# A change to a kernel

A Trainium2 kernel in raw Bass. Each change is traced through the code before it is run; then its result is given, and at the end why.

## The inputs

From the reference program:

~~~python
D_MODEL = 1024
BATCH = 1
SEQ = 512
DEPTH = 2
GRID_W = 64
CTX_LEN = 256
N_HEADS = 8
QK_NOPE = 64
QK_ROPE = 32
V_HEAD = 64
Q_LORA = 384
KV_LORA = 256
W_ATTN_IN = Q_LORA + KV_LORA + QK_ROPE
ATTN_SCALE = 1.0 / math.sqrt(QK_NOPE + QK_ROPE)
Q_BLOCK = 128
ROPE_THETA = 10000.0
FOURIER_GROUPS = 6
FOURIER_GROUP_W = 64
W_FOURIER = FOURIER_GROUPS * FOURIER_GROUP_W
SSM_GROUP_W = 16
SSM_GROUPS = 24
SSM_STATE = 64
W_SSM = SSM_GROUPS * SSM_GROUP_W
W_IN = W_ATTN_IN + W_FOURIER + W_SSM
N_BRANCH = 3
D_FF = 4 * D_MODEL
EPS = 1e-6
kernel_name = "hybrid_mla_fnet_s5_prefix_block"
~~~

The reference program's inputs, by name, type and shape:

~~~text
x: float32 [1, 512, 1024]
c: float32 [1, 1024]
ctx: float32 [1, 256, 1024]
c_ctx: float32 [1024]
ada_w: float32 [2, 1024, 6144]
ada_b: float32 [2, 6144]
ln1: float32 [2, 1024]
ln2: float32 [2, 1024]
w_in: float32 [2, 1024, 1440]
q_norm: float32 [2, 384]
w_uq: float32 [2, 384, 768]
kv_norm: float32 [2, 256]
w_ukv: float32 [2, 256, 1024]
ssm_a_re: float32 [2, 2, 24, 64]
ssm_a_im: float32 [2, 2, 24, 64]
ssm_log_step: float32 [2, 2, 24]
ssm_b_re: float32 [2, 2, 24, 64, 16]
ssm_b_im: float32 [2, 2, 24, 64, 16]
ssm_c_re: float32 [2, 2, 24, 16, 64]
ssm_c_im: float32 [2, 2, 24, 16, 64]
ssm_d: float32 [2, 384]
w_glu: float32 [2, 384, 384]
b_glu: float32 [2, 384]
w_br_attn: float32 [2, 512, 1024]
w_br_fourier: float32 [2, 384, 1024]
w_br_ssm: float32 [2, 384, 1024]
w_gate: float32 [2, 1024, 3072]
b_gate: float32 [2, 3072]
w_out: float32 [2, 1024, 1024]
w_mlp1: float32 [2, 1024, 4096]
w_mlp2: float32 [2, 4096, 1024]
final_norm: float32 [1024]
~~~

## The kernel

This version passes the check below. Parts that the changes do not touch are left out, as marked.

~~~python
from contextlib import ExitStack
import numpy as np
import concourse.bass as bass
from concourse import mybir
F32 = mybir.dt.float32
F32R = mybir.dt.float32r
ALU = mybir.AluOpType
ACT = mybir.ActivationFunctionType
AXX = mybir.AxisListType.X
P = 128
D = 1024
KD = D // P
# ... lines 13 to 34 left out
OUTS = BRANCHES + N_BRANCH
MLP = OUTS + N_OUT
N_TILES = MLP + QUARTERS * 16
ENDS = (2, 5, 9)
TURN = (0, 3, 1, 2)
def slots(l):
    before, between = 16, 5
    gates = [("gate", k) for k in range(1, N_GATES)]
    return (gates[:before - 1] + [("y", i) for i in range(3)] + gates[before - 1:before - 1 + between]
            + [("glu", o) for o in range(3)] + gates[before - 1 + between:-1]
            + [("key", 0), ("query", 0), ("query", 1), gates[-1]])
RAW_SLOTS, W_SLOTS = 2, 4
# ... lines 47 to 55 stand in the diff
MLP_ADA, MLP_IN, MLP_OUT = 3, 24, 40
FIRST_STORES = {13: (("out", 0), ("out", 1)), 14: (("out", 2),),
                15: (("kernel", 0), ("kernel", 1), ("out", 3), ("out", 4)),
                16: (("kernel", 2), ("kernel", 3), ("out", 5)), 17: (("kernel", 4), ("kernel", 5))}
IN_PAIRS = ((0, 1, 2, 0, 1, 2, 0, 1, 2, 0, 1, 0), (0, 1, 2, 0, 1, 2, 0, 1, 2, 3, 0, 1))
FIRST_GATE = (1, 3)
def gate_tile(k):
    return GATES + k + (k == N_GATES - 1)
def pair_tile(h2):
    return GATES + N_GATES + h2 - (h2 == 0)
def ada_tile(row, k):
    return (k // 4) * 8 + 4 * row + k % 4 if row < 2 else row * KD + k
EARLY = tuple(np.cumsum([0, 2 * KD, 4 * GROUPS, DEPTH * ADA_TILES, DEPTH * 2 * KD, P]).tolist())
class Signal:
    def __init__(self, sem, book):
        self.sem, self.book, self.new = sem, book, {}
        self.n, self.body, self.first = 0, None, 0
    def mark(self, key, by=1):
# ... lines 74 to 76 left out
    def at(self, key, turn=0):
        n, body = self.book.get(key, (1, None))
        if body is not None:
            n = turn * self.book["loop", body] + n
        return n
    def start_loop(self, name):
        self.body, self.first = name, self.n
    def end_loop(self, turns):
        k = self.n - self.first
# ... lines 86 to 88 left out
def build(nc, A, out, book):
    ctx = ExitStack()
    with ctx:
        BASE = 1152
        EXTRA, CONST = BASE, BASE + 15744
        RING = CONST + 8640
        HREG = RING + (RAW_SLOTS + 2 * W_SLOTS) * KD * P * 4
        REST = HREG + 2 * KD * TOK * 4
        def at(name, off, shape, dt=F32):
            return nc.alloc_sbuf_tensor_at(name, shape, dt, offset=off)
# ... lines 99 to 135 left out
        hh = at("hh", HREG, [P, KD, TOK], F32R)
        hl = at("hl", HREG + KD * TOK * 4, [P, KD, TOK], F32R)
        def rest(name, off, shape, dt=F32):
            return at(name, REST + off, shape, dt)
# ... lines 140 to 146 left out
        gt = at("gt", EXTRA, [P, 3, TOK])
        gl = (at("gl0", EXTRA, [P, 3, TOK]), at("gl1", HREG + 36864, [P, 3, TOK]))
        odd = at("odd", EXTRA + 9216, [P, 3, HL + HC])
# ... lines 150 to 165 left out
        pts = (rest("pt0", 67584, [P, 2, TOK // P, 2 * P]), at("pt1", HREG + 36864, [P, 2, TOK // P, 2 * P]))
        vws = [at(f"vw{j}", EXTRA + 13312 + 1024 * j, [P, KKV, P]) for j in range(2)]
# ... lines 168 to 179 left out
        osh = at("osh", HREG, [P, 3, TOK], F32R)
        osl = at("osl", HREG + 9216, [P, 3, TOK], F32R)
        ofh = at("ofh", HREG + 18432, [P, 3, TOK], F32R)
        ofl = at("ofl", HREG + 27648, [P, 3, TOK], F32R)
# ... lines 184 to 206 left out
        L0.c_in = at("c_in0", EXTRA, [P, 2, GROUPS, GP])
        L0.bbz = at("bbz0", EXTRA + 9216, [P, 2, 2, GROUPS, GP])
        L0.bin = [rest(f"bin0{j}", o, [P, 2, SG, CH, GP]) for j, o in enumerate((67584, 71680, 39936, 44032))]
        L0.t_in = [rest("t_in00", 82944, [P, SG * CH * GP]), at("t_in01", EXTRA + 4096, [P, SG * CH * GP])]
        L0.cz = [rest(f"cz0{j}", o, [P, 2, SG, CH + 2, GP]) for j, o in enumerate((55296, 60416, 75776))]
        L0.t_out = [at(f"t_out0{j}", EXTRA + 4096 + 2560 * j, [P, SG * (CH + 2) * GP]) for j in range(2)]
# ... lines 213 to 217 left out
        L1.bin = [rest(f"bin1{j}", W + 5120 * j, [P, 2, SG, CH, GP]) for j in range(2)]
        L1.cz = [rest(f"cz1{j}", W + 5120 * j, [P, 2, SG, CH + 2, GP]) for j in range(2)]
        L1.t_in = [rest(f"t_in1{j}", W + 10240 + 2560 * j, [P, SG * CH * GP]) for j in range(2)]
        L1.t_out = [rest(f"t_out1{j}", W + 10240 + 2560 * j, [P, SG * (CH + 2) * GP]) for j in range(2)]
        L1.c_in = rest("c_in1", W + 15360, [P, 2, GROUPS, GP])
        L1.bbz = rest("bbz1", W + 18432, [P, 2, 2, GROUPS, GP])
        L1.vsb = rest("vsb1", W + 24576, [P, 2, 15 * GP])
        L1.p_out = at("p_out1", EXTRA + 8192, [P, CH + 2, 2, GROUPS])
        L1.p_in = at("p_in1", EXTRA + 10112, [P, CH, 2, GROUPS])
        binT = at("binT", EXTRA + 11648, [P, SG, 2, P])
        first_at = ([HREG + 4096 * j for j in (0, 1, 2, 6, 7, 8)] + [REST + 89088, REST + 93184]
                    + [HREG + 4096 * j for j in (3, 4, 5, 9, 10, 11)] + [REST + 105472, REST + 109568])
# ... lines 230 to 240 stand in the diff
        bin_d = dram("bin_d", (P, GROUPS * 2 * P))
        cout_d = dram("cout_d", (DEPTH, P, GROUPS * 2 * P))
        toep_d = dram("toep_d", (DEPTH, P, GROUPS, P))
        zs_d = dram("zs_d", (DEPTH, 3, P, TOK))
        y_d = (dram("y_d0", (GROUPS, GP, CH, NC)), dram("y_d1", (GROUPS, GP, CH, NCL)))
        g_d = (dram("g_d0", (N_GATES, P, TOK)), dram("g_d1", (N_GATES, P, LAT)))
        x_d = dram("x_d", (P, KD, TOK))
        signals = []
        def signal(name):
            signals.append(Signal(ctx.enter_context(nc.semaphore(name)), book.setdefault(name, {})))
            signals[-1].name = name
            return signals[-1]
        consts_in = signal("consts_in")
        early_in = signal("early_in")
        ada_used = signal("ada_used")
        ada_row = signal("ada_row")
        ada_turned = signal("ada_turned")
        ada_ready = signal("ada_ready")
        silu_ready = signal("silu_ready")
        w_turn = signal("w_turn")
# ... lines 261 to 267 stand in the diff
        prep_act = signal("prep_act")
        prep_dve = signal("prep_dve")
        prep_pe = signal("prep_pe")
        bin_stored = signal("bin_stored")
        c_stored = [signal(f"c_stored{j}") for j in range(3)]
        v_stored = [signal(f"v_stored{j}") for j in range(2)]
        x_part = [signal(f"x_part{j}") for j in range(4)]
        x_in = signal("x_in")
        x_spilled = signal("x_spilled")
        sq_ready = signal("sq_ready")
        sq_used = signal("sq_used")
        sq_summed = signal("sq_summed")
# ... lines 280 to 361 left out
        def product(pe, p, w, kts, xh, xl, n, first, last):
            ins = None
            for i, (kw, kx) in enumerate(kts):
                for j, (ww, xx) in enumerate(((whi, xh), (whi, xl), (wlo, xh))):
                    for a, b in spans(n):
                        ins = pe.matmul(ps[:, p % 4, a:b], ww[:, w % W_SLOTS, kw * P:(kw + 1) * P],
                                        xx[:, kx, a:b], start=(first and i == 0 and j == 0),
# ... lines 369 to 377 left out
                ins = pe.matmul(ps[:, p, a:b], whi[:, w % W_SLOTS, k * P:(k + 1) * P], hl[:, k, a:b],
                                start=False, stop=(k == KD - 1))
            return ins
        def product_step(pe, p, w, k, xh, xl, n):
            return product(pe, p, w, [(k, k)], xh, xl, n, k == 0, k == KD - 1)
        def mlp_pairs(l):
            return 3 if l == 0 else 4
        def mlp_first(l):
            return 2 if l == 0 else 3
        def pt_slot(l, h2, g):
            return ((TOK if l == 0 else LAT) // 256 * h2 + g + 1) % 2
        def wait_w(pe, t):
# ... lines 390 to 415 stand in the diff
                ins = pe.matmul(ps[:, norm_pair(key), a:b], ones[:, :], diag[:, a:b], start=True, stop=True)
            ins.then_inc(rstd_spread.sem, rstd_spread.mark(key))
        pick = ident[:, :].rearrange("p (j s) -> p j s", s=32)[:, :, 0:2]
        def ada_home(i):
            if i < ADA_FIRST:
                o = ps[:, 2, 512 * i:512 * i + 512]
                return o[:, 0:256], rows_first[:, i], o[:, 256:272]
            if i < ADA_MIXER:
                return ps[:, 3, 768:1024], rows_mixer[:, :], ps[:, 3, 768:784]
# ... lines 425 to 433 stand in the diff
            s -= 8 * ADA_FIRST
            if s < 8 * (ADA_MIXER - ADA_FIRST):
# ... lines 436 to 442 stand in the diff
            w, slot = ada_slot(s)
            pe.wait_ge(ada_full[slot].sem, ada_full[slot].at(s | 1 if s < 8 * ADA_FIRST else s))
            for j in range(4):
                ins = pe.matmul(sums[32 * j:32 * j + 32], svec[:, u, :], w[:, 256 * j:256 * j + 256],
                                start=(u == 0), stop=(u == 7))
            ins.then_inc(ada_used.sem, ada_used.mark(s))
        def pe_turn(pe, i):
            _, rows, o = ada_home(i)
            o = o.rearrange("p (q j c) -> p q j c", q=2, c=2)
            pe.wait_ge(ada_row.sem, ada_row.at(i))
            for q in range(2):
                ins = pe.matmul(o[:, q], rows[:, q * P:(q + 1) * P], pick, start=True, stop=True, skip_group_check=True)
            ins.then_inc(ada_turned.sem, ada_turned.mark(i))
# ... lines 456 to 463 stand in the diff
            o = ada_home(i)[2].rearrange("p (q j c) -> p q j c", q=2, c=2)
            dve.wait_ge(ada_turned.sem, ada_turned.at(i))
            dve.tensor_tensor(ada[:, l, 8 * b:8 * b + 8, :].rearrange("p (j q) c -> p q j c", q=2), o,
                              ada_b[:, l, 8 * b:8 * b + 8].rearrange("p (j q) -> p q j", q=2).unsqueeze(3).to_broadcast(
                                  [P, 2, 4, 2]), ALU.add).then_inc(ada_ready.sem, ada_ready.mark(i))
            dve.wait_ge(ada_ready.sem, ada_ready.at(i))
        def dve_gain(dve, l, w, k0, k1):
            r0 = ada_tile((1, 4)[w], k0)
            dve.scalar_tensor_tensor(gain[:, l, w, k0:k1], ada[:, l, r0:r0 + k1 - k0, :], 1.0,
                                     ln[:, l, w, k0:k1].unsqueeze(2).to_broadcast([P, k1 - k0, 2]),
                                     ALU.add, ALU.mult).then_inc(ada_ready.sem, ada_ready.mark(("gain", l, w, k0)))
            dve.wait_ge(ada_ready.sem, ada_ready.at(("gain", l, w, k0)))
# ... lines 476 to 520 left out
        def act_kernels(act, l, c):
            u = c % 2
            act.wait_ge(prep_pe.sem, prep_pe.at((l, "v", c)))
            if c >= 2:
                act.wait_ge(v_stored[u].sem, v_stored[u].at((l, c - 2)))
            act.copy(s5[l].vsb[:, u, :], kernel_bank(l, c)).then_inc(prep_act.sem, prep_act.mark((l, "v", c)))
        def store_outputs(sp, l, c):
            u = c % len(s5[l].cz)
            sp.wait_ge(prep_dve.sem, prep_dve.at((l, "out", c)))
            sp.dma_start(cout_d[l].rearrange("p (r g s) -> p r g s", r=2, g=GROUPS)[:, :, SG * c:SG * c + SG, :],
                         s5[l].cz[u][:, :, :, 1:CH + 1, :].rearrange("p r g a b -> p r g (a b)")).then_inc(
                             c_stored[u].sem, c_stored[u].mark((l, c), 16))
        def store_kernels(sp, l, c):
            u = c % 2
            sp.wait_ge(prep_act.sem, prep_act.at((l, "v", c)))
            for j in range(SG):
                v = s5[l].vsb[32 * j:32 * j + GP, u, 0:P]
                window = bass.AP(v.tensor, v.offset, [v.ap[0], (GP, CH), (1, P)])
                sp.dma_start(toep_d[l].rearrange("(r p) g f -> p r g f", p=GP)[:, :, SG * c + j, :], window).then_inc(
                    v_stored[u].sem, v_stored[u].mark((l, c), 16))
# ... lines 541 to 560 left out
        def pe_layer(pe, l):
# ... lines 562 to 600 left out
            if l == 0:
                for k, steps in ((0, range(8, 11)), (1, range(11, 14))):
                    first_tiles(range(2), k)
                    for s in steps:
                        pe_ada(pe, s)
# ... lines 606 to 608 left out
                pe_ada(pe, 14)
                pe_ada(pe, 15)
# ... lines 611 to 613 left out
                pe_turn(pe, 1)
                for k in range(3, KD):
                    first_tiles(range(2), k)
                pe.wait_ge(ada_ready.sem, ada_ready.at(1))
# ... lines 618 to 649 left out
                pe_kernels(pe, 0, 4)
                pe_kernels(pe, 0, 5)
                pe.wait_ge(us_in.sem, us_in.at((0, CH - 1)))
                pe.wait_ge(in_act.sem, in_act.at((0, 8)))
                chunk_inputs(0)
                pe.wait_ge(prep_act.sem, prep_act.at((0, "v", 5)))
                for q in range(1, 6):
                    chunk_inputs(q)
                pe.wait_ge(in_act.sem, in_act.at((0, 10)))
                tile(GATES, FIRST_GATE[0])
                pe.wait_ge(bu_act.sem, bu_act.at((0, 5)))
                pe.wait_ge(bu_dve.sem, bu_dve.at((0, 5)))
# ... lines 662 to 668 stand in the diff
                pe.wait_ge(in_dve.sem, in_dve.at((l, 1)))
                tile(4, 1)
                pe.wait_ge(in_dve.sem, in_dve.at((l, 2)))
                tile(5, 2)
                pe.wait_ge(in_act.sem, in_act.at((l, 3)))
# ... lines 674 to 680 stand in the diff
                    chunk_inputs(q)
                pe.wait_ge(sn_root.sem, sn_root.at((l, 1)))
                tile(6, 0)
                pe.wait_ge(bu_act.sem, bu_act.at((l, 5)))
                pe.wait_ge(bu_dve.sem, bu_dve.at((l, 5)))
                pe.wait_ge(in_act.sem, in_act.at((l, 4)))
                tile(7, 1)
                tile(8, 2)
                tile(9, 3)
                pe.wait_ge(in_act.sem, in_act.at((l, 6)))
                tile(10, 0)
                pe.wait_ge(in_act.sem, in_act.at((l, 7)))
# ... lines 693 to 699 left out
            blocks = range(n // P)
            for b in blocks:
# ... lines 702 to 709 left out
            pe.wait_ge(fr_pq.sem, fr_pq.at((l, len(blocks) - 1)))
# ... lines 711 to 721 left out
            def project(p, h2, block, xs, m, first, last):
                w = (t0 + pair_tile(h2)) % W_SLOTS
                hi, lo = (v[:, w, block * P:block * P + P] for v in (whi, wlo))
                for i, (ww, xx) in enumerate(((hi, xs[0]), (hi, xs[1]), (lo, xs[0]))):
                    for a, b in spans(m):
                        ins = pe.matmul(ps[:, p, a:b], ww, xx[:, a:b], start=(first and i == 0), stop=(last and i == 2))
# ... lines 728 to 764 left out
            for s, (what, k) in enumerate(order):
# ... lines 766 to 799 left out
            def branch(seq):
# ... lines 801 to 811 left out
                first = ENDS[j] + 1 - len(xs)
                for i, (xh, xl, k) in enumerate(xs):
                    b = 10 * m + first + i
# ... lines 815 to 825 left out
            for h2 in range(4):
# ... lines 827 to 861 left out
                modulation = ADA_FIRST + h2 if l == 0 else None
# ... lines 863 to 867 left out
                for u, (j, b) in enumerate(units):
# ... lines 869 to 884 left out
                    if l == 0 and 2 <= u < 10:
                        if u == 2:
                            pe.wait_ge(v_act.sem, v_act.at((l, h2)))
                        if u % 2:
                            for s in (u - 3, u - 2):
                                pe_ada(pe, 8 * modulation + s)
# ... lines 891 to 894 left out
                if l == 0:
                    pe_turn(pe, modulation)
# ... lines 897 to 908 left out
                    ins = product_step(pe, m, w + m, k, mh, ml, n)
                    if k == KD - 1:
                        ins.then_inc(w_used.sem, w_used.mark(w + m))
            for m in range(3, N_OUT):
                wait_w(pe, w + m)
                pe.wait_ge(x_add.sem, x_add.at((l, m - 3)))
                product(pe, m % 3, w + m, full, mh, ml, n, True, True).then_inc(w_used.sem, w_used.mark(w + m))
            pe_norm(pe, (l, 2), n)
            pe.wait_ge(x_add.sem, x_add.at((l, KD - 1)))
            base = t0 + MLP
            early = mlp_first(l)
            for t in range(QUARTERS * 16):
# ... lines 921 to 929 stand in the diff
                        pe.wait_ge(relu_ready.sem, relu_ready.at((l, pq_, pm)))
                    else:
                        pe.wait_ge(x_add.sem, x_add.at((l, "mlp", pq_, pm - KD)))
                wait_w(pe, base + t)
                if t == early - 1:
                    for k in range(KD):
                        pe.wait_ge(hi_ready.sem, hi_ready.at((l, 2, k)))
                        for i in range(early):
                            high_step(pe, i, base + i, k, n)
                        pe.wait_ge(lo_ready.sem, lo_ready.at((l, 2, k)))
                        for i in range(early):
                            ins = low_step(pe, i, base + i, k, n)
# ... lines 942 to 948 stand in the diff
                elif m == KD:
                    for k in range(KD):
                        pe.wait_ge(midl_ready.sem, midl_ready.at((l, q, k)))
                        ins = product_step(pe, t % pairs, base + t, k, midh, midl, n)
                    ins.then_inc(w_used.sem, w_used.mark(base + t))
                elif m > KD:
                    product(pe, t % pairs, base + t, full, midh, midl, n, True, True).then_inc(
                        w_used.sem, w_used.mark(base + t))
# ... lines 957 to 963 stand in the diff
                    if MLP_IN <= t < MLP_IN + 2 * S5_PARTS:
                        pe_half(pe, 1, t - MLP_IN)
                    if t == MLP_OUT:
                        pe.wait_ge(prep_act.sem, prep_act.at((1, "bin", 2 * S5_PARTS - 1)))
                    if MLP_OUT <= t < MLP_OUT + 2 * S5_PARTS and (t - MLP_OUT) % 2 == 0:
                        pe_kernels(pe, 1, (t - MLP_OUT) // 2)
            if l == 0:
                pe.wait_ge(ada_ready.sem, ada_ready.at(ADA_MLP[-1]))
                pe.wait_ge(prep_act.sem, prep_act.at((1, "v", S5_PARTS - 1)))
            pe_norm(pe, (l + 1, 1), n)
        block = ctx.enter_context(nc.Block())
        @block.tensor
        def _(pe):
            pe.wait_ge(ones_ready.sem, ones_ready.at(1))
            pe.wait_ge(silu_ready.sem, silu_ready.at(0))
            for s in range(4):
                pe_ada(pe, s)
            pe_sums(pe, (0, 1), TOK)
            pe_ada(pe, 4)
            pe_ada(pe, 5)
            pe_spread(pe, (0, 1), TOK)
            pe_ada(pe, 6)
            pe_ada(pe, 7)
            pe_turn(pe, 0)
# ... lines 988 to 992 left out
        def _(sp):
            def load_ada(step):
                w, slot = ada_slot(step)
                sp.dma_start(w[:], A["ada_w"][step]).then_inc(ada_full[slot].sem, ada_full[slot].mark(step, 16))
            def load_w(t):
                if t >= RAW_SLOTS:
                    sp.wait_ge(w_split.sem, 2 * (t - RAW_SLOTS + 1))
                sp.dma_start(raw[:, t % RAW_SLOTS, :], w_main[t]).then_inc(raw_full[t % RAW_SLOTS].sem, 16)
            for j in range(4):
                sp.dma_start(x[:, 2 * j:2 * j + 2, :], A["x_t"][:, 2 * j:2 * j + 2, :]).then_inc(
                    x_part[j].sem, x_part[j].mark(0, 16))
            for step in range(KD // 2):
                load_ada(step)
            load_w(0)
            load_w(1)
            for step in range(KD // 2, 2 * KD):
                load_ada(step)
            for t in range(2, n_all):
                load_w(t)
                for what, c in FIRST_STORES.get(t, ()):
                    (store_outputs if what == "out" else store_kernels)(sp, 0, c)
                late = t - (MLP + MLP_OUT + 6)
                if 0 <= late < 2 * S5_PARTS and late % 2 == 0:
                    store_outputs(sp, 1, late // 2)
                    store_kernels(sp, 1, late // 2)
                if t == BRANCHES + RAW_SLOTS - 1:
                    for u in range(3):
                        sp.wait_ge(g_stored[u].sem, g_stored[u].at((0, N_GATES - 3 + u)))
                    sp.wait_ge(w_used.sem, w_used.at(gate_tile(N_GATES - 1)))
                    for step in range(8 * ADA_FIRST, 8 * ADA_MIXER):
                        if step >= 8 * ADA_FIRST + 3:
                            sp.wait_ge(ada_used.sem, ada_used.at(step - 3))
                        load_ada(step)
                ahead = t - W_SLOTS - RAW_SLOTS
                if ahead in (OUTS, N_TILES - 8, N_TILES + OUTS):
                    key = (1, 1) if ahead == N_TILES - 8 else (ahead // N_TILES, 2)
                    if key == (1, 1):
# ... lines 1030 to 1040 stand in the diff
        def _(pool):
            def split(t0, u, i):
                pool.wait_ge(raw_full[u % 2].sem, i * 32 + 16 * (u // 2 + 1))
                if t0:
                    pool.wait_ge(w_used.sem, i * 4 + (u - 3))
                pool.sem_inc(w_turn.sem, 1)
                pool.tensor_scalar(whi[:, u, :], raw[:, u % 2, :], 1.0, 0.0, ALU.mult, ALU.add).then_inc(
                    w_split.sem, 1)
                pool.wait_ge(w_split.sem, i * 8 + (2 * u + 1))
                pool.tensor_tensor(wlo[:, u, :], raw[:, u % 2, :], whi[:, u, :].bitcast(F32), ALU.subtract).then_inc(
                    w_split.sem, 1)
            for u in range(W_SLOTS):
# ... lines 1053 to 1066 left out
            act.activation(sqt[:, k % 2, 0:n], x[:, k, 0:n], ACT.Square).then_inc(
                sq_ready.sem, sq_ready.mark((key, k)))
        def act_squares(act, key, n):
            for k in range(KD):
                act_square(act, key, n, k)
        def act_root(act, key, n):
            act.wait_ge(sq_summed.sem, sq_summed.at(key))
            act.activation(root[:, 0:n // 64], ps[:, norm_pair(key), 0:n // 64], ACT.Sqrt, bias=eps_col[:, 0:1],
                           scale=1.0 / D).then_inc(rms_ready.sem, rms_ready.mark(key))
        def act_norm(act, l, w, n):
            if l or w == 2:
                act_squares(act, (l, w), n)
# ... lines 1079 to 1090 stand in the diff
            for s, (a, b) in enumerate(spans(n)):
                ins = act.activation(hh[:, k, a:b], nt[:, k % 2, a:b], ACT.Identity, bias=ada[:, l, at_, s:s + 1])
            ins.then_inc(hi_ready.sem, hi_ready.mark((l, w, k)))
        def act_layer(act, l):
            n, ncl = (TOK, NC) if l == 0 else (LAT, NCL)
            if l == 0:
                for k in range(KD // 2):
                    act_hi(act, 0, 1, TOK, k)
                act_rows(act, 1)
                for k in range(KD // 2, KD):
                    act_hi(act, 0, 1, TOK, k)
                for dst, name in ((b_gate, "b_gate"), (qkn, "qkn"), (b_glu, "b_glu"), (ssm_d, "ssm_d"),
                                  (fnorm, "fnorm"), (rope, "rope")):
                    act.dma_start(dst[:], A[name]).then_inc(consts_in.sem, consts_in.mark(0, 16))
                load_c(act, 0)
            else:
# ... lines 1107 to 1112 stand in the diff
                    act.wait_ge(c_stored[j].sem, c_stored[j].at((1, S5_PARTS - 2 + j)))
                    act.wait_ge(v_stored[j].sem, v_stored[j].at((1, S5_PARTS - 2 + j)))
                act.dma_start(bint[:].rearrange("p g r s -> p (g r s)"), bin_d).then_inc(
                    bint_in.sem, bint_in.mark(l, 16))
            def evacuate(i, dst, p):
                act.wait_ge(w_used.sem, w_used.at(l * N_TILES + i))
                m = TOK if i < 6 else n
                act.copy(dst[:, 0:m], pair(p, m)).then_inc(in_act.sem, in_act.mark((l, i)))
            def square(q, src, k, m):
                if k >= 2:
                    act.wait_ge(sn_used.sem, sn_used.at((l, q, k - 2)))
                act.activation(sq_s[:, k % 2, 0:m], src[:, k, 0:m], ACT.Square).then_inc(
# ... lines 1125 to 1161 left out
            if l == 0:
# ... lines 1163 to 1191 left out
                act.wait_ge(c_stored[2].sem, c_stored[2].at((0, 5)))
# ... lines 1193 to 1225 left out
            if l == 0:
                for j in range(3):
                    act.wait_ge(c_stored[j].sem, c_stored[j].at((0, S5_PARTS - 3 + j)))
                for j in range(2):
                    act.wait_ge(v_stored[j].sem, v_stored[j].at((0, S5_PARTS - 2 + j)))
# ... lines 1231 to 1302 left out
            y0, glu0 = order.index(("y", 0)), order.index(("glu", 0))
            for s, (what, k) in enumerate(order):
# ... lines 1305 to 1348 left out
            for h2 in range(4):
# ... lines 1350 to 1370 left out
                for u, (j, b) in enumerate(units):
# ... lines 1372 to 1388 left out
                    if l == 0 and u == 10:
                        act_rows(act, ADA_FIRST + h2)
                    if h2 == 3 and l and u == 1:
                        load_gates(0)
                if h2 == 3:
                    act.wait_ge(pv_done.sem, pv_done.at((l, 3, groups - 2)))
                    load_gates(1)
                    if l == 0:
                        act.wait_ge(ada_turned.sem, ada_turned.at(ADA_MIXER - 1))
# ... lines 1398 to 1411 left out
            for t in range(QUARTERS * 16):
# ... lines 1413 to 1422 left out
                if l == 0:
# ... lines 1424 to 1429 left out
                    step = t - MLP_ADA
                    if 0 <= step < MLP_STEPS and step % 8 == 7:
                        act_rows(act, ADA_MLP[step // 8])
                    if MLP_IN <= t < MLP_IN + 2 * S5_PARTS:
                        act_half(act, 1, t - MLP_IN)
                    if MLP_OUT <= t < MLP_OUT + 2 * S5_PARTS and (t - MLP_OUT) % 2 == 0:
# ... lines 1436 to 1444 left out
        def _(act):
# ... lines 1446 to 1463 left out
            act_rows(act, 0)
# ... lines 1465 to 1487 left out
        def dve_norm(dve, l, w, n, first=0, last=KD):
            def lo(k):
                dve.wait_ge(hi_ready.sem, hi_ready.at((l, w, k)))
                at_ = ada_tile(0 if w == 1 else 3, k)
                for s, (a, b) in enumerate(spans(n)):
# ... lines 1493 to 1496 left out
            for k in range(first, last):
                if k >= 2:
                    dve.wait_ge(lo_ready.sem, lo_ready.at((l, w, k - 2)))
                for s, (a, b) in enumerate(spans(n)):
# ... lines 1501 to 1503 left out
                if k > first:
# ... lines 1505 to 1517 left out
        def dve_layer(dve, l):
# ... lines 1519 to 1524 left out
            if l == 0:
                dve_norm(dve, 0, 1, TOK, 0, KD // 2)
                dve_ada(dve, 1)
# ... lines 1528 to 1533 left out
                table_rows(dve, 0)
                input_tables(dve, 0, 0)
                inputs(2)
                for c in range(1, S5_PARTS):
                    input_tables(dve, 0, c)
                dve.wait_ge(consts_in.sem, consts_in.at(0))
                dve.tensor_scalar(b_gate[:], b_gate[:], 0.5, None, ALU.mult).then_inc(
                    ada_ready.sem, ada_ready.mark("gate"))
                spread_inputs(dve, 0)
                for c in range(S5_PARTS):
                    output_tables(dve, 0, c)
                dve.wait_ge(c_stored[2].sem, c_stored[2].at((0, 5)))
# ... lines 1546 to 1552 stand in the diff
                dve.wait_ge(sn_root.sem, sn_root.at((l, q)))
                dve.reciprocal(rs[:, 0:m], rs[:, 0:m]).then_inc(rstd_ready.sem, rstd_ready.mark((l, "s", q)))
                dve.wait_ge(rstd_ready.sem, rstd_ready.at((l, "s", q)))
                for k in range(kts):
                    ins = dve.scalar_tensor_tensor(src[:, k, 0:m], src[:, k, 0:m], qkn[:, l, q * KQ + k:q * KQ + k + 1],
                                                   rs[:, 0:m], ALU.mult, ALU.mult)
                ins.then_inc(sn_scale.sem, sn_scale.mark((l, q)))
            for q in range(6):
                dve.wait_ge(bu_done.sem, bu_done.at((l, q)))
                for ri in range(2):
                    v = ps[64:128, 3 - q % 2 if l else 2 + q % 2, ri * 512:ri * 512 + 4 * NC].rearrange(
                        "p (g c) -> p g c", c=NC)
# ... lines 1565 to 1575 left out
            def steps_apart(first, last):
                for c in range(first, last):
# ... lines 1578 to 1586 left out
            def steps(first, last):
                if l:
                    steps_apart(first, last)
                    return
                for c in range(first, last):
# ... lines 1592 to 1612 left out
            if l == 0:
                steps(0, SCAN_FOLD[0])
            else:
                steps(0, SCAN_NORM)
                scale(1, zkv, rs_s, KKV, TOK)
                steps(SCAN_NORM, SCAN_SPLIT)
                scale(0, zq, rs_q, KQ, n)
                steps(SCAN_SPLIT, SCAN_FOLD[1])
# ... lines 1621 to 1623 left out
            if l == 0:
                steps(SCAN_FOLD[0], SCAN_LATE)
                scale(1, zkv, rs_s, KKV, TOK)
                scale(0, zq, rs_q, KQ, n)
                steps(SCAN_LATE, NC)
            else:
                steps(SCAN_FOLD[1], NC)
# ... lines 1631 to 1641 left out
            for i in range(3):
                dve.wait_ge(y_done.sem, y_done.at((l, i)))
                p = TURN[(order.index(("y", 0)) + i) % 4]
# ... lines 1645 to 1669 left out
            for h2 in range(4):
                for j in range(2):
# ... lines 1672 to 1677 left out
                    p = j if h2 else TURN[order.index(("query", j)) % 4]
# ... lines 1679 to 1692 left out
                for u, (j, b) in enumerate(units):
# ... lines 1694 to 1709 left out
                if l == 0:
                    dve_ada(dve, ADA_FIRST + h2)
# ... lines 1712 to 1747 left out
            def residual(m, p, row):
                for s, (a, b) in enumerate(spans(n)):
                    ins = dve.scalar_tensor_tensor(x[:, m, a:b], pair(p, n)[:, a:b],
                                                   ada[:, l, ada_tile(row, m), s:s + 1],
                                                   x[:, m, a:b], ALU.mult, ALU.add)
                return ins
            dve.wait_ge(x_in.sem, x_in.at(("out", l)))
            for m in range(KD):
                if m == KD - 1:
                    add_squares(dve, (l, 2), m - 1, n)
                dve.wait_ge(w_used.sem, w_used.at(l * N_TILES + OUTS + m))
                residual(m, m % 3, 2).then_inc(x_add.sem, x_add.mark((l, m)))
                if 0 < m < KD - 1:
                    add_squares(dve, (l, 2), m - 1, n)
            invert(dve, (l, 2), n)
# ... lines 1763 to 1769 stand in the diff
                if m < KD:
                    dve.wait_ge(relu_ready.sem, relu_ready.at((l, q, m)))
                    if m >= 2:
                        dve.wait_ge(midl_ready.sem, midl_ready.at((l, q, m - 2)))
                    dve.tensor_tensor(ms[:, m % 2, 0:n], mr[:, m % 2, 0:n], mr[:, m % 2, 0:n], ALU.mult).then_inc(
                        msq_ready.sem, msq_ready.mark((l, q, m)))
                    dve.wait_ge(msq_ready.sem, msq_ready.at((l, q, m)))
                    dve.wait_ge(midh_ready.sem, midh_ready.at((l, q, m)))
                    dve.tensor_tensor(midl[:, m, 0:n], ms[:, m % 2, 0:n], midh[:, m, 0:n].bitcast(F32),
                                      ALU.subtract).then_inc(midl_ready.sem, midl_ready.mark((l, q, m)))
                else:
                    m -= KD
                    if q == QUARTERS - 1 and m == KD - 1:
                        add_squares(dve, (l + 1, 1), m - 1, n)
                    dve.wait_ge(w_used.sem, w_used.at(base + t))
                    residual(m, t % mlp_pairs(l), 5).then_inc(x_add.sem, x_add.mark((l, "mlp", q, m)))
                    if q == QUARTERS - 1 and 0 < m < KD - 1:
                        add_squares(dve, (l + 1, 1), m - 1, n)
                if l == 0:
                    if KD <= t < KD + 5:
                        (coefficients, powers, inverses, input_weights, table_rows)[t - KD](dve, 1)
                    for c in range(S5_PARTS):
                        if t == MLP_IN - 2 + 2 * c:
                            input_tables(dve, 1, c)
                        if t == MLP_OUT - 2 + 2 * c:
                            if c == 0:
# ... lines 1796 to 1802 stand in the diff
                                dve_gain(dve, 1, w, k, k + KD // 2)
            dve.wait_ge(x_add.sem, x_add.at((l, "mlp", QUARTERS - 1, KD - 1)))
        def do(dve, ins, key):
            ins.then_inc(prep_dve.sem, prep_dve.mark(key))
            dve.wait_ge(prep_dve.sem, prep_dve.at(key))
        steps_done = [0]
        def tt(dve, o, a, b, op, key=None):
            steps_done[0] += 1
            do(dve, dve.tensor_tensor(o, a, b, op), key or ("step", steps_done[0]))
        def ts(dve, o, a, c1, c2, op1, op2=None):
            steps_done[0] += 1
            do(dve, dve.tensor_scalar(o, a, c1, c2, op1, op2) if op2 else dve.tensor_scalar(o, a, c1, c2, op1),
               ("step", steps_done[0]))
        def stt(dve, o, a, c, b, op1, op2, key=None):
            steps_done[0] += 1
            do(dve, dve.scalar_tensor_tensor(o, a, c, b, op1, op2), key or ("step", steps_done[0]))
# ... lines 1819 to 1920 left out
        def output_tables(dve, l, c):
            turns = len(s5[l].cz)
            u = c % turns
            if c == 0:
                dve.wait_ge(prep_c_loaded.sem, prep_c_loaded.at(l))
                if l:
                    dve.wait_ge(prep_pe.sem, prep_pe.at((l, "bin", 2 * S5_PARTS - 1)))
            if c >= turns:
                dve.wait_ge(prep_pe.sem, prep_pe.at((l, "v", c - turns)))
                dve.wait_ge(c_stored[u].sem, c_stored[u].at((l, c - turns)))
            wide(dve, s5[l].c_in, s5[l].p_out, SG * c, CH + 2, s5[l].cz[u], s5[l].t_out, True, (l, "out", c))
        @block.vector
        def _(dve):
# ... lines 1934 to 1945 left out
            dve_ada(dve, 0)
# ... lines 1947 to 1957 left out
def lay_out(inp):
# ... lines 1959 to 1969 left out
    aw = a["ada_w"].reshape(L, KD, P, ADA_TILES, P)[:, :, :, order].reshape(L, KD, P, ADA_BLOCKS, D)
    t["ada_w"] = f(aw.transpose(0, 3, 1, 2, 4).reshape(L * ADA_TILES, P, D))
# ... lines 1972 to 1978 left out
    for l in range(L):
# ... lines 1980 to 1999 left out
        main.append(br.reshape(P, N_BRANCH, D).transpose(1, 0, 2))
        main.append(tiles(a["w_out"][l]))
        w1, w2 = tiles(a["w_mlp1"][l]), tiles(a["w_mlp2"][l])
        for q in range(QUARTERS):
            main.append(w1[q * KD:(q + 1) * KD])
            main.append(w2[:, :, q * D:(q + 1) * D])
# ... lines 2006 to 2022 left out
        np.eye(P, dtype=np.float32))], 1))
# ... lines 2024 to 2043 left out
def kernel(**inputs):
# ... lines 2045 to 2055 left out
    return np.ascontiguousarray(y.transpose(2, 1, 0).reshape(1, LAT, D))
~~~

## The check

Each version is built for the chip and then run in the instruction-level simulator with its race detector on. The run must end, and the outputs must be finite and agree with the reference within bounds. A version can fail by a data race, a semaphore race, a deadlock, NaN or inf, wrong values, a read of memory that it has not written, or a refusal by the build. The simulator fills memory that was never written with NaN and refuses most reads of bytes that still belong to an earlier tile. The race detector takes semaphore waits and drains, with what follows from them, as order. Queue order serves between TensorE's matmuls and transposes, except in the row-tile case below; on another engine it does not order a compute instruction's write after an earlier compute instruction's read, whatever the distance. It also counts as data races, when nothing orders them, two engines on one PSUM bank and 32-partition quadrant, reads included; two matmuls from different row tiles of one tiling mode into one bank and quadrant; and two Pool instructions in which different Q7 cores both read or both write the same 16 partitions, the cores being counted from each operand's start partition. A wait on an engine's compute instruction covers its earlier compute instructions. Most reads of SBUF or PSUM bytes last written under another tensor's name are refused, padding included.

## Change 1, to the kernel above

~~~diff
--- before.py
+++ after.py
@@ -47,9 +47,10 @@
 ADA_TILES = 48
 ADA_BLOCKS = ADA_TILES // 8
 ADA_FIRST, ADA_MIXER = 2, ADA_BLOCKS
-ADA_GAPS = {(0, 2): 6, (1, 1): 8, (1, 2): 11}
-ADA_MLP = (7, 9, 10)
-ADA_ORDER = (*range(ADA_MIXER), 6, *ADA_MLP, 8, 11)
+ADA_GAPS = {(0, 2): (6, 7), (1, 1): (8, 9), (1, 2): (11,)}
+ADA_MLP = (10,)
+ADA_SPREAD = {(0, 2): (2, 7), (1, 1): (2, 7), (1, 2): (2, 5)}
+ADA_AFTER = {3: 2, 4: 3, 5: 4, 6: 5, 8: 5, 9: 7, 10: 6, 11: 8}
 MLP_STEPS = 8 * len(ADA_MLP)
 S5_PARTS = 6
 SG = GROUPS // S5_PARTS
@@ -230,11 +231,14 @@
         ada_first = [at(f"ada_first{j}", o, [P, D]) for j, o in enumerate(first_at)]
         ada_mixer = [at(f"ada_mixer{j}", o, [P, D]) for j, o in enumerate(
             [EXTRA + 4096 * j for j in range(3)])]
-        ada_gap = [at(f"ada_gap{j}", HREG + (6144 if j < 4 else 30720) + 4096 * (j % 4), [P, D]) for j in range(8)]
+        ada_gap = [at(f"ada_gap{j}", o, [P, D]) for j, o in enumerate(
+            [HREG + 6144 + 4096 * j for j in range(4)] + [HREG + 30720 + 4096 * j for j in range(4)]
+            + [REST + 86016 + 4096 * j for j in range(6)] + [EXTRA, EXTRA + 4096])]
         ada_mlp = [at(f"ada_mlp{j}", EXTRA + 4096 * j, [P, D]) for j in range(2)]
         rows_first = rest("rows_first", 7168, [P, 2, 256])
         rows_mixer = at("rows_mixer", EXTRA + 12288, [P, 256])
         rows_mlp = rest("rows_mlp", W + 26496, [P, 256])
+        rows_gap = at("rows_gap", EXTRA + 14336, [P, 256])
         ps = ctx.enter_context(nc.psum_tensor("ps", [P, 4, 1024], F32))
         def dram(name, shape):
             return nc.dram_tensor(name, shape, F32, kind="Internal").ap()
@@ -261,7 +265,7 @@
         w_split = signal("w_split")
         w_used = signal("w_used")
         ones_ready = signal("ones_ready")
-        ada_full = [signal(f"ada_full{u}") for u in range(8)]
+        ada_full = [signal(f"ada_full{u}") for u in range(16)]
         raw_full = [signal(f"raw_full{u}") for u in range(RAW_SLOTS)]
         prep_loaded = signal("prep_loaded")
         prep_c_loaded = signal("prep_c_loaded")
@@ -390,26 +394,28 @@
             pe.wait_ge(w_split.sem, 2 * (t + 1))
         def norm_pair(key):
             return 1 if key == (DEPTH, 1) else 3
-        def pe_sums(pe, key, n):
+        def pe_sums(pe, key, n, between=()):
             p = norm_pair(key)
             pe.wait_ge(sq_used.sem, sq_used.at((key, KD - 2)))
             for b in range(n // P):
                 pe.matmul(ps[:, p, 2 * b:2 * b + 2], sqa[:, b * P:b * P + P], ones[:, 0:2],
                           start=(b == 0), stop=False, skip_group_check=True)
+            for u in between:
+                pe_ada(pe, u)
             pe.wait_ge(sq_ready.sem, sq_ready.at((key, KD - 1)))
             for b in range(n // P):
                 ins = pe.matmul(ps[:, p, 2 * b:2 * b + 2], sqt[:, (KD - 1) % 2, b * P:b * P + P], ones[:, 0:2],
                                 start=False, stop=True, skip_group_check=True)
             ins.then_inc(sq_summed.sem, sq_summed.mark(key))
         def pe_norm(pe, key, n):
-            pe_sums(pe, key, n)
-            for u in range(4):
-                if key in ADA_GAPS:
-                    pe_ada(pe, 8 * ADA_GAPS[key] + u)
+            steps = [8 * i + u for i in ADA_GAPS.get(key, ()) for u in range(8)]
+            first, second = ADA_SPREAD.get(key, (0, 0))
+            pe_sums(pe, key, n, steps[:first])
+            for u in steps[first:second]:
+                pe_ada(pe, u)
             pe_spread(pe, key, n)
-            for u in range(4, 8):
-                if key in ADA_GAPS:
-                    pe_ada(pe, 8 * ADA_GAPS[key] + u)
+            for u in steps[second:]:
+                pe_ada(pe, u)
         def pe_spread(pe, key, n):
             pe.wait_ge(diag_ready.sem, diag_ready.at(key))
             for a, b in spans(n):
@@ -425,9 +431,13 @@
             c = 256 + 16 * (i - ADA_MIXER)
             if i in ADA_MLP:
                 return ps[:, 3, 0:256], rows_mlp[:, :], ps[:, 3, c:c + 16]
-            if i == ADA_GAPS[0, 2]:
-                return ps[:, 2, 0:256], rows_mlp[:, :], ps[:, 3, c:c + 16]
-            return ps[:, 2, 0:256] if i == ADA_GAPS[1, 1] else ps[:, 3, 512:768], rows_mixer[:, :], ps[:, 3, 768:784]
+            if i in ADA_GAPS[0, 2]:
+                return ((ps[:, 2, 0:256], rows_mlp[:, :], ps[:, 3, c:c + 16]) if i == ADA_GAPS[0, 2][0] else
+                        (ps[:, 2, 512:768], rows_gap[:, :], ps[:, 3, c:c + 16]))
+            if i in ADA_GAPS[1, 1]:
+                return ((ps[:, 2, 0:256], rows_mixer[:, :], ps[:, 3, 768:784]) if i == ADA_GAPS[1, 1][0] else
+                        (ps[:, 2, 512:768], rows_gap[:, :], ps[:, 3, 784:800]))
+            return ps[:, 3, 512:768], rows_mixer[:, :], ps[:, 3, 768:784]
         def ada_slot(s):
             if s < 8 * ADA_FIRST:
                 return ada_first[s], s // 2
@@ -436,7 +446,12 @@
                 return ada_mixer[s % 3], s % 3
             i = s // 8 + ADA_FIRST
             s %= 8
-            return (ada_mlp[s % 2], s % 2) if i in ADA_MLP else (ada_gap[s], s)
+            if i in ADA_MLP:
+                return ada_mlp[s % 2], s % 2
+            for blocks in ADA_GAPS.values():
+                if i in blocks:
+                    s += 8 * blocks.index(i)
+            return ada_gap[s], s
         def pe_ada(pe, s):
             i, u = divmod(s, 8)
             sums = ada_home(i)[0]
@@ -456,8 +471,8 @@
         def act_rows(act, i):
             sums, rows, _ = ada_home(i)
             act.wait_ge(ada_used.sem, ada_used.at(8 * i + 7))
-            if i > ADA_FIRST:
-                act.wait_ge(ada_turned.sem, ada_turned.at(ADA_ORDER[ADA_ORDER.index(i) - 1]))
+            if i in ADA_AFTER:
+                act.wait_ge(ada_turned.sem, ada_turned.at(ADA_AFTER[i]))
             act.copy(rows, sums).then_inc(ada_row.sem, ada_row.mark(i))
         def dve_ada(dve, i):
             l, b = divmod(i, ADA_BLOCKS)
@@ -662,7 +677,8 @@
             else:
                 for k in range(KD):
                     first_tiles(range(2), k)
-                pe_turn(pe, ADA_GAPS[1, 1])
+                for i in ADA_GAPS[1, 1]:
+                    pe_turn(pe, i)
                 tile(2, 2)
                 pe.wait_ge(in_dve.sem, in_dve.at((l, 0)))
                 tile(3, 0)
@@ -674,7 +690,7 @@
                 square_sums(1, KKV, TOK)
                 pe.wait_ge(us_in.sem, us_in.at((l, CH - 1)))
                 pe.wait_ge(bint_in.sem, bint_in.at(l))
-                pe.wait_ge(ada_ready.sem, ada_ready.at(ADA_GAPS[1, 1]))
+                pe.wait_ge(ada_ready.sem, ada_ready.at(ADA_GAPS[1, 1][-1]))
                 chunk_inputs(0)
                 pe.wait_ge(in_act.sem, in_act.at((l, 5)))
                 for q in range(1, 6):
@@ -921,9 +937,9 @@
                 q, m = divmod(t, 16)
                 pairs = mlp_pairs(l)
                 if l == 0 and t == 2:
-                    pe.wait_ge(ada_row.sem, ada_row.at(ADA_GAPS[0, 2]))
+                    pe.wait_ge(ada_row.sem, ada_row.at(ADA_GAPS[0, 2][-1]))
                 if l and t == 3:
-                    pe.wait_ge(ada_ready.sem, ada_ready.at(ADA_GAPS[1, 2]))
+                    pe.wait_ge(ada_ready.sem, ada_ready.at(ADA_GAPS[1, 2][0]))
                 if t >= pairs:
                     pq_, pm = divmod(t - pairs, 16)
                     if pm < KD:
@@ -942,7 +958,7 @@
                             if k == KD - 1:
                                 ins.then_inc(w_used.sem, w_used.mark(base + i))
                     if l:
-                        pe_turn(pe, ADA_GAPS[1, 2])
+                        pe_turn(pe, ADA_GAPS[1, 2][0])
                 elif t >= early and m < KD:
                     product(pe, t % pairs, base + t, full, hh, hl, n, True, True).then_inc(
                         w_used.sem, w_used.mark(base + t))
@@ -957,7 +973,8 @@
                 if l == 0:
                     step = t - MLP_ADA
                     if 0 <= step <= MLP_STEPS and step % 8 == 0:
-                        pe_turn(pe, (ADA_GAPS[0, 2], *ADA_MLP)[step // 8])
+                        for i in ADA_MLP[step // 8 - 1:step // 8] if step else ADA_GAPS[0, 2]:
+                            pe_turn(pe, i)
                     if 0 <= step < MLP_STEPS and step % 2:
                         for u in (step - 1, step):
                             pe_ada(pe, 8 * ADA_MLP[u // 8] + u % 8)
@@ -1030,11 +1047,18 @@
                         sp.wait_ge(w_used.sem, w_used.at(N_TILES - 9))
                     else:
                         sp.wait_ge(br_dve.sem, br_dve.at((key[0], KD - 1, 2)))
-                    for u in range(8):
-                        load_ada(8 * ADA_GAPS[key] + u)
+                    if key == (1, 1):
+                        for j in range(2):
+                            sp.wait_ge(c_stored[j].sem, c_stored[j].at((1, S5_PARTS - 2 + j)))
+                            sp.wait_ge(v_stored[j].sem, v_stored[j].at((1, S5_PARTS - 2 + j)))
+                    for i in ADA_GAPS[key]:
+                        for u in range(8):
+                            load_ada(8 * i + u)
                 step = t - (MLP + MLP_ADA + 2)
                 if t < N_TILES and 0 <= step < MLP_STEPS:
-                    if step >= 2:
+                    if step < 2:
+                        sp.wait_ge(ada_used.sem, ada_used.at(8 * ADA_GAPS[0, 2][-1] + 6 + step))
+                    else:
                         sp.wait_ge(ada_used.sem, ada_used.at(8 * ADA_MLP[(step - 2) // 8] + (step - 2) % 8))
                     load_ada(8 * ADA_MLP[step // 8] + step % 8)
         @block.gpsimd
@@ -1079,12 +1103,13 @@
                 act_root(act, (l, w), n)
             for k in range(KD):
                 if k == 2 and (l, w) in ADA_GAPS:
-                    act.wait_ge(ada_used.sem, ada_used.at(8 * ADA_GAPS[l, w] + 7))
+                    act.wait_ge(ada_used.sem, ada_used.at(8 * ADA_GAPS[l, w][0] + 7))
                 act_hi(act, l, w, n, k)
             if (l, w) == (1, 1):
                 act.wait_ge(bin_stored.sem, bin_stored.at(S5_PARTS - 1))
             if (l, w) in ADA_GAPS:
-                act_rows(act, ADA_GAPS[l, w])
+                for i in ADA_GAPS[l, w]:
+                    act_rows(act, i)
         def act_hi(act, l, w, n, k):
             at_ = ada_tile(0 if w == 1 else 3, k)
             act.wait_ge(nt_ready.sem, nt_ready.at((l, w, k)))
@@ -1107,6 +1132,7 @@
                 act_norm(act, l, 1, TOK)
             act.wait_ge(lo_ready.sem, lo_ready.at((l, 1, KD - 1)))
             if l == 1:
+                act.wait_ge(ada_turned.sem, ada_turned.at(ADA_GAPS[1, 1][-1]))
                 act.dma_start(x_d, x[:, :, :]).then_inc(x_spilled.sem, x_spilled.mark(l, 16))
                 act.wait_ge(x_spilled.sem, x_spilled.at(l))
                 for j in range(2):
@@ -1546,7 +1572,8 @@
             else:
                 invert(dve, (l, 1), TOK)
                 dve_norm(dve, l, 1, TOK)
-                dve_ada(dve, ADA_GAPS[1, 1])
+                for i in ADA_GAPS[1, 1]:
+                    dve_ada(dve, i)
                 for i in range(3):
                     inputs(i)
             def scale(q, src, rs, kts, m):
@@ -1763,7 +1790,7 @@
             dve_norm(dve, l, 2, n)
             dve.wait_ge(lo_ready.sem, lo_ready.at((l, 2, KD - 1)))
             if l:
-                dve_ada(dve, ADA_GAPS[1, 2])
+                dve_ada(dve, ADA_GAPS[1, 2][0])
             base = l * N_TILES + MLP
             for t in range(QUARTERS * 16):
                 q, m = divmod(t, 16)
@@ -1796,7 +1823,7 @@
                                 spread_inputs(dve, 1)
                             output_tables(dve, 1, c)
                     if t == MLP_ADA + MLP_STEPS + 2:
-                        for i in (ADA_GAPS[0, 2], *ADA_MLP):
+                        for i in (*ADA_GAPS[0, 2], *ADA_MLP):
                             dve_ada(dve, i)
                         for w in range(2):
                             for k in (0, KD // 2):
~~~

### Trace

1. The diff in order.
 - Constants: (0,2) and (1,1) now carry two ada blocks each, ADA_MLP is (10,), and ADA_SPREAD and ADA_AFTER are new.
 - Buffers: `ada_gap` has 16 slots (HREG, REST+86016..110592, EXTRA..+8192); `rows_gap` is EXTRA+14336..15360.
 - `ada_full` goes from 8 to 16 semaphores.
 - `pe_sums`/`pe_norm` interleave steps differently.
 - `ada_home` adds bank 5 (`ps[:, 2, 512:768]`) and turn columns 784:800.
 - `ada_slot` offsets by block; `act_rows` waits through ADA_AFTER.
 - PE turns, waits for `ada_row` and `ada_ready`, SP loads and waits, ACT waits and DVE gathers follow suit.

2. Is every block computed once and in time? Layer 1 blocks are 6..11: (6,7), (8,9), (11), (10). `dve_gain` for layer 1 uses rows 1 and 4. `ada_tile(1,k)` falls in tiles 4..7 and 12..15, so blocks 6 and 7; row 4 is tiles 32..39, block 10. The DVE now gathers at t = 3+8+2 = 13 from `(*ADA_GAPS[0, 2], *ADA_MLP)` = 6,7,10, before the gains. Row 2 is block 8 and row 3 block 9, both gathered in layer 1's first norm; row 5 is block 11. Each precedes its use.

3. Slots. (0,2): block 6 takes slots 0..7 and block 7 takes 8..15. `blocks.index(i)` gives +0 and +8. SP issues 16 loads, one per `ada_full` semaphore, so none is shared in flight. Slots 0 and 1 are reused for block 10. SP waits `ada_used.at(8*7+6+step)` = 62, then 63. Those are the last readers of slots 14 and 15, the bytes of `ada_mlp[0]` and `[1]`, and PE order puts the earlier waits on `ada_full[0]`, `[1]` before them. Steps 2..7 wait on 80..85.

4. Does that SP wait deadlock? It stands at tile MLP+5. Steps 62 and 63 run in `pe_norm(pe, (0, 2))`, before MLP tile 0, and need only loads queued earlier. No cycle.

5. PE in (0,2): `steps[:2]`, the last-square sums, `steps[2:7]`, the spread, then block 6 step 7 and all of block 7. ACT reaches k=2 after the spread and waits for step 55; that step waits only for its DMA. hh tiles k≥2 start at HREG+6144 and hl tiles k≥2 at HREG+30720, where slots 0..7 lie. ACT waits for block 6 alone, which owns them; hl writes follow `hi_ready`. For (1,2) the split is 2, 3, 3 steps: one block, slots 0..7.

6. PSUM, early steps. The open square-sum group is in bank 6 (`ps[:, 3, 0:12]`), while the interleaved ada steps write bank 4 or, for (1,2), bank 7. A `first_mm` clears only its own 2 KiB bank in the written quadrants (the Trainium skill, PSUM page), so the open sums keep their bits. Could the DVE still be reading pair 2? In (0,2) its last tile is m=5 (5%3=2); for (1,1) it is t=62. In both cases the DVE's residual comes before add_squares index 6, and PE waits `sq_used ... KD - 2` before the interleaving.

7. Bank 5. ACT copies block 7's sums after step 63. PE's next pair 2 tile, t=2, waits `ada_row.at(7)`, which also covers ACT's copy of block 6. In layer 1 the two turns wait for `ada_row` 8 and 9 before `tile(2, 2)`.

8. Turns. At t=3 blocks 6 and 7 land in bank 6 at columns 256 and 272. The `lo_ready` waits of the early tiles put the DVE's spread reads before. Block 10 sums then go to columns 0:256; clearing bits leaves the turned data. At step 8 the slice `ADA_MLP[0:1]` turns block 10 into 320:336. The DVE reads all three at t=13 after `ada_turned`. Could pe_half at t=24 meet that read? PE at t=24 waits for `x_add` of t=21, which the DVE posts after t=13. In layer 1 columns 768:800 are in bank 7; `ada_ready.at(9)` gates chunk_inputs.

9. Row buffers. `rows_gap` is used by 7, then 9; ADA_AFTER[9]=7. `rows_mixer` goes 5, 8, 11 and `rows_mlp` 6, 10, all chained. `rows_gap` overlaps `vws[1]` and binT (EXTRA+11648..15744). For block 7, ACT's wait for step 63 follows the PE attention reads. binT work starts around t=22, while rows 7 are turned at t=3. For block 9, ACT first waits `bin_stored.at(S5_PARTS - 1)`. Later reuse by ACT is closed by the new `ada_turned.at(9)` wait, and by the DVE through dve_ada. Its top, 15360, is below EXTRA's 15744.

10. Slots 14 and 15 in (0,2): ada_mixer shares EXTRA. SP waits `br_dve.at((0, KD-1, 2))`, after the attention loop that used the mixer steps and after the last branch. Gate loads into those bytes (`gl0`) are consumed by then.

11. Slots 8..13, REST+86016..110592. RING ends at 66496, HREG at 115648. If W = 86016, `rows_mlp` ends at REST+113536, and the slots cover W+0..24576, exactly cz1 through bbz1, stopping at vsb1. W's definition is left out, but the fit supports it. For (1,1), SP waits `w_used` of MLP tile 55, past pe_kernels at t=50, and `c_stored`/`v_stored` (1,4) and (1,5). With two cz slots these are the last stores; SP issued them by MLP+56, the gap loads come at MLP+62, and each store waited for prep_dve. So DVE, PE and DMA readers are all behind.

12. Would the same bytes be live in (0,2), as mixed operands or norm scratch? Those placements are not printed. `first_at` skips REST+86016..89088 and 97280..105472; no printed line makes those bytes live in the second norm.

13. Layer 1 ACT now waits `ada_turned.at(9)` before the spill. PE turns 8 and 9 after `first_tiles`, needing rows already copied in act_norm and `lo_ready`, none of which needs the spill. No cycle. Operands keep their forms, and ACT reads PSUM fp32 as before.

14. Weighing. No printed line gives a fault. The riskiest new access is the gap load into REST+86016.. and EXTRA, closed by the `c_stored` wait for (1,1), by `br_dve` for (0,2), and by `ada_used` 62/63 for the MLP reuse. The residual risk is an unseen tenant of W in (0,2), a possible data race. The forecast is a pass.

Verdict before the run: it passes the check (chance of passing: 73 in 100).

### Result

The version failed with a data race.

~~~text
PsumBankConflict: PSUM bank conflict (core 0): DVE READ(ps) and the earlier PE WRITE(ps) both use PSUM bank 7, partitions 0-31, and nothing orders them: the earlier instruction is PE instruction #7322 and engine DVE is only synchronized with PE instructions through #7320.
Prior Instruction I-8284 :  PE Matmult out=[dt.float32@ps_set+3864:[[4096, 128], [1, 8]]] in=[dt.float32@early_49_set+240:[[368, 128], [32, 4], [1, 2]], dt.float32@rows_gap_209_set+128:[[256, 128], [1, 128]]] start_tensor_calc=True stop_tensor_calc=True tile_size=(128, 128) tile_position=(0, 0)  update:S[ada_turned]++1
Current Instruction I-17413 : DVE TensorTensor wait:S[ada_turned]>=10 out=[dt.float32@ada_52_set+128:[[192, 128], [2, 2], [4, 4], [1, 2]]] in=[dt.float32@ps_set+3840:[[4096, 128], [1, 16]], dt.float32@early_49_set+176:[[368, 128], [1, 2], [2, 4], [0, 2]]] op=AluOpType.add  update:S[ada_ready]++1
~~~

## Trying a fix

The DVE instruction reads 16 columns at ps offset 3840, columns 768:784 of pair 3: block 8's gather in `dve_ada`. The PE write at 3864, eight columns of 784:800 through `rows_gap`, is the second matmul of block 9's `pe_turn`. Both lie in bank 7. PE issues the turns back to back. The DVE's wait, `ada_turned` >= 10, reaches #7320, the end of turn 8; turn 9's #7322 follows unordered. Disjoint columns do not help. The change set this off by placing block 9 at `ps[:, 3, 784:800]` and looping both calls. A repair must finish turn 9 before the first gather; one DVE wait does so without holding PE between turns. Blocks 6, 7 and 10 are gathered after t=12's `w_used`, later than their turns; block 11 stands alone.

~~~diff
--- before.py
+++ after.py
@@ -1573,4 +1573,5 @@
                 invert(dve, (l, 1), TOK)
                 dve_norm(dve, l, 1, TOK)
+                dve.wait_ge(ada_turned.sem, ada_turned.at(ADA_GAPS[1, 1][-1]))
                 for i in ADA_GAPS[1, 1]:
                     dve_ada(dve, i)
~~~

With the wait, both gathers follow both turns, and PE's `ada_ready.at(9)` wait still holds `chunk_inputs` back. Turn 9 needs `ada_row` 9, its loads and the `lo_ready` signals, which the DVE posts earlier, so no cycle arises. No byte or count changes. The remaining risk is a later fault that this one hid, likely among the unprinted tenants of EXTRA and REST in layer 1. That leaves a pass likely. Chance of passing: 82 in 100.

The patched version passed the check.

The run confirms that the added wait closes the conflict, with no further fault reported; the patched version was not run on a chip. It cures the fault and keeps the change whole, giving up only a start of gather 8 before turn 9. "A repair must finish turn 9 before the first gather" is too strong: holding turn 9 until gather 8 ends would also do. The forecast's `lo_ready` need rests on the left-out `first_tiles`.

## Why change 1 failed

The rule is in the check and in the Trainium skill's PSUM page: a TensorE write meeting a VectorE read in one bank and quadrant raises `PSUM_COLLISION`, even at disjoint columns, and the reader mostly gets wrong data. Before the change block 8 was turned alone, and its `ada_ready` gated `chunk_inputs(0)`. A chip is exposed whenever the two overlap in time (not run).

The trace in hindsight. Step 8 went wrong. It said "In layer 1 columns 768:800 are in bank 7; `ada_ready.at(9)` gates chunk_inputs", which protects the reads only from later PE work. It treated the two turns as one event and never set gather 8 against turn 9.

The same step has a smaller error. PE at t=24 waits for `relu_ready`, since t−3 = 21 gives pm = 5, below KD; it does not wait for `x_add`. The conclusion there stands: PE at t=18 waits for `x_add` of t=15, which the DVE posts after its gathers at t=13.

Step 11 has a slip that did not decide the run. Its "each store waited for prep_dve" holds for `store_outputs`; `store_kernels` waits for `prep_act`. The kernel stores read `vsb1`, at which the slots stop if `W` is 86016, as that step supposes.

Step 14's "No printed line gives a fault" fell with step 8. The possible race over W that it kept as a residual risk was not reported, and the patched version keeps that placement.

To carry over. When one PSUM result becomes two in the same bank and quadrant, check the consumer's first read against the producer's second write, not only against what follows the pair. Disjoint columns do not separate two engines.
